# A change to a kernel

A Trainium2 kernel in Tile for eight cores. Each change is traced through the code before it is run; then its result is given, and at the end why.

## The inputs

From the reference program:

~~~python
D_MODEL = 1024
BATCH = 1
SEQ = 512
DEPTH = 1
D_A = 512
HEAD_DIM_A = 128
N_HEADS_A = D_A // HEAD_DIM_A
CHUNK_A = 64
N_HEADS_B = 8
HEAD_DIM_B = 64
D_B = N_HEADS_B * HEAD_DIM_B
IDX_HEADS = 8
IDX_DIM = 64
TOPK_MAX = 256
Q_BLOCK = 128
N_BUCKETS = 32
MAX_DISTANCE = 128
ALPHA = (2 * DEPTH) ** 0.25
BETA = (8 * DEPTH) ** -0.25
LN_EPS = 1e-5
RMS_EPS = 1e-6
SPLITS = [D_A, D_A, D_A, D_A, D_B, D_B, D_B, D_B, IDX_HEADS * IDX_DIM, IDX_DIM, IDX_HEADS, D_MODEL, D_MODEL]
N_IN = sum(SPLITS)
kernel_name = "hgrn2_dsa_gated_hybrid_deepnorm"
_drawn_inputs = setup_float32
def setup_float32(seed: int = 0) -> dict:
    key = jax.random.key(0)
    ks = jax.random.split(key, 12)
    f32 = jnp.float32
    x = jax.random.normal(ks[0], (BATCH, SEQ, D_MODEL), f32)
    w_in = jax.random.normal(ks[1], (DEPTH, D_MODEL, N_IN), f32) * D_MODEL ** -0.5
    b_in = jax.random.normal(ks[2], (DEPTH, N_IN), f32) * 0.02
    w_up_a = jax.random.normal(ks[3], (DEPTH, D_A, D_MODEL), f32) * (D_A ** -0.5) * BETA
    w_up_b = jax.random.normal(ks[4], (DEPTH, D_B, D_MODEL), f32) * (D_B ** -0.5) * BETA
    w_out = jax.random.normal(ks[5], (DEPTH, D_MODEL, D_MODEL), f32) * (D_MODEL ** -0.5) * BETA
    lb_logits = jax.random.normal(ks[6], (DEPTH, D_A), f32) * 0.5
    norm_a_g = 1.0 + 0.02 * jax.random.normal(ks[7], (DEPTH, D_A), f32)
    rel_bias = jax.random.normal(ks[8], (N_BUCKETS, N_HEADS_B), f32) * 0.5
    ln_g = 1.0 + 0.02 * jax.random.normal(ks[9], (DEPTH, D_MODEL), f32)
    ln_b = 0.02 * jax.random.normal(ks[10], (DEPTH, D_MODEL), f32)
    return {"x": x, "w_in": w_in, "b_in": b_in, "w_up_a": w_up_a, "w_up_b": w_up_b, "w_out": w_out,
            "lb_logits": lb_logits, "norm_a_g": norm_a_g, "rel_bias": rel_bias, "ln_g": ln_g, "ln_b": ln_b}
def setup_float32(seed=0):
    import zlib
    import numpy as np
    out = dict(_drawn_inputs(seed))
    spreads = {}
    factors = {'b_in': 8.0,
     'w_up_b': 2.876,
     'norm_a_g': 8.0,
     'rel_bias': 8.0,
     'ln_g': 2.845,
     'ln_b': 2.92}
    for name, (base, spread) in spreads.items():
        noise = np.random.default_rng([zlib.crc32(name.encode()), seed]).standard_normal(out[name].shape)
        drawn = base * np.exp(spread * noise) if base else spread * noise
        out[name] = __import__('jax').numpy.asarray(drawn.astype(out[name].dtype))
    for name, factor in factors.items():
        out[name] = (out[name] * factor).astype(out[name].dtype)
    return out
def setup_inputs():
    return {k: jnp.asarray(v).astype(jnp.bfloat16) for k, v in setup_float32(0).items()}
~~~

## The kernel

This version passes the check below. Lines that stand in the diff are not repeated here, as marked.

~~~python
import math
import numpy as np
import ml_dtypes
import concourse.bass as bass
from concourse import mybir
BF = mybir.dt.bfloat16
F32 = mybir.dt.float32
A = mybir.AluOpType
AF = mybir.ActivationFunctionType
AX = mybir.AxisListType
GROUPS = [list(range(8))]
ALPHA = 2.0 ** 0.25
BIG = -1e30
NEG = -3e38
def input_shard_spec():
    return {}
def _bucket(d):
    d = np.maximum(d, 0)
    df = np.maximum(d, 1).astype(np.float32)
    large = 16 + (np.log(df / np.float32(16)) / np.float32(math.log(128 / 16)) * np.float32(16)).astype(np.int32)
    large = np.minimum(large, 31)
    return np.where(d < 16, d, large)
def _consts():
# ... lines 24 to 30 stand in the diff
        mid = (t // B) * B + H
        for c in range(128):
            if c >= mid[c]:
# ... lines 34 to 43 stand in the diff
    oh[bk, np.arange(1024)] = 1
    cm = np.zeros((8, 128, 256), np.float32)
    for r in range(8):
        p = np.arange(128)
        half, hf, i = p // 64, (p % 64) // 32, p % 32
        pos = 256 * hf + 32 * r + i
        s = 256 * half[:, None] + np.arange(256)[None, :]
        cm[r] = np.where(s <= pos[:, None], 0.0, BIG)
# ... lines 52 to 58 stand in the diff
    out = outs[0]
    C = _consts()
    D = {k: nc.inline_tensor(np.ascontiguousarray(v), name="c_" + k) for k, v in C.items()}
    vhd = nc.vector.partition_id() % 2
    gpid = nc.gpsimd.partition_id()
    w_in = ins["w_in"][0].rearrange("(a p) n -> p a n", p=128)
    b_in = ins["b_in"]
    x = ins["x"][0]
    dma = nc.sync.dma_start
    pe, act, dve, pool = nc.tensor, nc.scalar, nc.vector, nc.gpsimd
# ... lines 69 to 76 stand in the diff
            return sb.tile(shape, dt, name=name)
        def PM(name, shape=(128, 512), dt=F32):
            return pm.tile(list(shape), dt, name=name, tag="pm")
        ident_t = T("ident", [128, 128])
        ident = ident_t[:]
        bqi = T("bqi", [128, 584])
# ... lines 83 to 90 stand in the diff
        dma(out=ident, in_=D["ident"][:, :])
        dma(out=wki[:], in_=w_in[:, :, 4608:4680])
        dma(out=bqi[0:1, :], in_=b_in[:, 4096:4680])
        spid = nc.scalar.partition_id()
# ... lines 95 to 109 stand in the diff
        jd = pid // 2
        act.preload_act_table_set("natural_log_exp_and_others")
        cm = T("cm", [128, 256])
        dma(out=cm[:], in_=D["cm"][bass.ds(pid, 1), :, :].rearrange("o p c -> (o p) c"))
        w4 = T("w4", [128, 4, 8, 128])
        w64 = T("w64", [128, 8, 4, 64])
        dma(out=w4[:, 1, :, :], in_=w_in[:, :, bass.ds(jd * 128 + 512, 128)])
        dma(out=bfi[0:1, :, :], in_=b_in[:, 512:1536].rearrange("o (s c) -> o s c", s=2)[:, :, bass.ds(jd * 128, 128)])
        def load_s(s):
            return dma(out=w4[:, s, :, :], in_=w_in[:, :, bass.ds(jd * 128 + 512 * s, 128)])
        def load_64(i, s):
            dma(out=w64[:, :, i, :], in_=w_in[:, :, bass.ds(pid * 64 + 2048 + 512 * s, 64)])
        def early_loads(after):
# ... lines 123 to 128 stand in the diff
                load_64(2, 0)
                load_64(3, 3)
                load_s(0)
# ... lines 132 to 138 stand in the diff
                dma(out=lrow[:, 1, :], in_=ins["ln_b"][0:1, :])
        lev = T("lev", [128, 1152])
# ... lines 141 to 147 stand in the diff
        wua = T("wua", [128, 4, 1024])
        wub = T("wub", [128, 4, 1024])
        wo = T("wo", [128, 8, 1024])
        upa = ins["w_up_a"][0].rearrange("(a p) d -> p a d", p=128)
        upb = ins["w_up_b"][0].rearrange("(a p) d -> p a d", p=128)
        wov = ins["w_out"][0].rearrange("(a p) d -> p a d", p=128)
        def late_load(tile, src, a, hold):
            act.copy(tile[0:1, a, 0:1], hold)
            dma(out=tile[:, a:a + 2, :], in_=src[:, a:a + 2, :])
        o1 = T("o1", [128, 512])
        pool.memset(o1[:], 1.0)
        qib = T("qib", [128, 4, 128])
        pool.memset(qib[:], 0.0)
        dm = T("dm", [128, 512])
# ... lines 162 to 170 stand in the diff
        lst = T("lst", [128, 129], F32)
        pool.memset(lst[:, 0:1], 3e38)
        pa = T("pa", [128, 2, 64])
        pb = T("pb", [128, 2, 64])
        for e in range(2):
            pool.tensor_copy(pa[:, e, :], ident[:, 0:64])
            pool.tensor_copy(pb[:, e, :], ident[:, 64:128])
        i2 = T("i2", [128, 64])
        pool.tensor_tensor(i2[:], ident[:, 0:64], ident[:, 64:128], A.add)
        nid = T("nid", [128, 128])
        pool.tensor_scalar(nid[:], ident, -1.0, None, A.mult)
        prv = T("prv", [128, 128])
        pool.tensor_copy(prv[:].rearrange("p (a i) -> p a i", i=32), ident.rearrange("p (a i) -> p a i", i=32)[:, :, ::-1])
        qz = T("qz", [128, 2, 8, 64])
# ... lines 185 to 195 stand in the diff
        tp = pt.tile([128, 4, 128], BF, name="tp", tag="tp")
        for k in range(4):
            pe.transpose(tp[:, k, :], xmy[:, k * 128:(k + 1) * 128], ident)
        xTm = T("xTm", [128, 8, 64])
        xo = xTm[:].rearrange("p (c k) m -> p k c m", c=2)
        xi = tp[:].rearrange("p k (c m) -> p k c m", c=2)
        dve.tensor_copy(xo[:, 0:2], xi[:, 0:2])
        act.copy(xo[:, 2:4], xi[:, 2:4])
        wki2 = T("wki2", [128, 8, 2, 64])
        bki2 = T("bki2", [128, 2, 64])
        for d in range(2):
            dve.tensor_copy(wki2[:, :, d, :], wki[:, :, 0:64])
            dve.tensor_copy(bki2[:, d, :], bqi[:, 512:576])
        ps = PM("ps", (128, 64))
        for k in range(8):
            pe.matmul(ps[:], lhsT=wki2[:, k].rearrange("p a b -> p (a b)"), rhs=xTm[:, k, :], start=(k == 0), stop=False)
        pe.matmul(ps[:], lhsT=bki2[:].rearrange("p a b -> p (a b)"), rhs=o1[:, 0:64], start=False, stop=True)
        kim = T("kim", [128, 64])
        act.copy(kim[:], ps[:])
        act.copy(w4[0:1, 2, 0, 0:1], kim[0:1, 0:1])
        kia = T("kia", [128, 8, 64])
        xTa = T("xTa", [128, 8, 512])
        with tc.collective(replica_groups=GROUPS, shared_outs=[kia[:]], sems=1, stream="ki") as cc:
            inc = cc.remote_dma_broadcast_einops(kia[:], kim[:], remote_sem=cc.sems[0], repeat="R p f -> S p R f")
            cc.wait_inc(cc.sems[0], inc, acquire=[kia[:]])
        with tc.collective(replica_groups=GROUPS, shared_outs=[xTa[:]], sems=1, stream="xT") as cc:
            inc = cc.remote_dma_broadcast_einops(xTa[:], xTm[:].rearrange("p k m -> p (k m)"), remote_sem=cc.sems[0], repeat="R p f -> S p R f")
            cc.wait_inc(cc.sems[0], inc, acquire=[xTa[:]])
        xt5 = xTa[:].rearrange("p r (k h i) -> p r k h i", k=8, h=2)
        def x_nat(k):
            return xt5[:, :, k, :, :].rearrange("p r h i -> p h r i")
        def x_rank(k):
            return xTa[:].rearrange("p r (k m) -> p r k m", k=8)[:, :, k, :]
        ps = PM("ps", (128, 4, 64))
        for c in range(4):
            for k in range(8):
                pe.matmul(ps[:, c, :], lhsT=wqi[:, k, c * 128:c * 128 + 128], rhs=xTm[:, k, :], start=(k == 0), stop=False)
            pe.matmul(ps[:, c, :], lhsT=bqi[:, c * 128:c * 128 + 128], rhs=o1[:, 0:64], start=False, stop=True)
        dve.tensor_copy(qib[0:64, :, 0:64], ps[0:64, :, :])
        act.copy(qib[64:128, :, 64:128], ps[64:128, :, :])
        ps = PM("ps", (64, 8))
        for k in range(8):
            pe.matmul(ps[:], lhsT=xTm[:, k, :], rhs=wki[:, k, 64:72], start=(k == 0), stop=False)
        lastw = pe.matmul(ps[:], lhsT=o1[:, 0:64], rhs=bqi[:, 576:584], start=False, stop=True)
        wsel = T("wsel", [128, 4], F32)
        psv = ps[:].rearrange("p (a b) -> p a b", b=2)
        dve.tensor_copy(wsel[0:64, :], psv[:, :, 0])
        dve.tensor_copy(wsel[64:128, :], psv[:, :, 1])
        wd = T("wd", [128, 4, 64])
# ... lines 245 to 251 stand in the diff
        for c in range(4):
            ps = PM("ps")
            pe.matmul(ps[:], lhsT=qib[:, c, :], rhs=kin, start=True, stop=True)
            if c % 2:
                lastrl = dve.tensor_scalar(rl[:, c, :], ps[:], 0.0, None, A.max)
            else:
                act.activation(rl[:, c, :], ps[:], AF.Relu)
        sc = pw.tile([128, 256], F32, name="sc", tag="sc")
        for h in range(2):
            o = sc[h * 64:h * 64 + 64, :]
            pe.matmul(o, lhsT=ident[:, h * 64:h * 64 + 64], rhs=cm[:], start=True, stop=False)
            for c in range(4):
                lastsc = pe.matmul(o, lhsT=wd[:, c, :], rhs=rl[:, c, h * 256:h * 256 + 256], start=False, stop=(c == 3))
        first = load_s(2)
        early_loads(first)
        xTh = T("xTh", [128, 8, 8, 32])
        with tc.issue_after(lastrl.ins):
          dve.tensor_copy(xTh[:].rearrange("p k r i -> p r k i"), xt5[:, :, :, bass.ds(vhd, 1), :].rearrange("p r k h i -> p r k (h i)"))
        wk = T("wk", [128, 256], F32)
        cur = sc
        for i in range(16):
            m8 = lst[:, 1 + 8 * i:9 + 8 * i]
            dve.max(m8, cur[:])
            if i < 15:
                dve.match_replace(wk[:], m8, cur[:], NEG)
            cur = wk
        lb = T("lb", [64, 129], F32)
        dve.tensor_copy(lb[:], lst[64:128, :])
        cand = T("cand", [64, 129], F32)
        dve.tensor_tensor(cand[:], lst[0:64, :], lb[:, ::-1], A.min)
        red = T("red", [64, 1], F32)
        dve.tensor_reduce(red[:], cand[:], AX.X, A.max)
        thr = T("thr", [128, 1], F32)
        for h in range(2):
            dve.tensor_scalar(thr[h * 64:h * 64 + 64, :], red[:], -1e29, None, A.max)
        pen = T("pen", [128, 256])
        penop = dve.tensor_scalar(pen[:], sc[:], thr[:], BIG, A.is_lt, A.mult)
        fhi = T("fhi", [128, 2, 128])
        flo = T("flo", [128, 2, 128])
        V = T("V", [128, 2, 128])
        hi = T("hi", [128, 2, 128])
        lo = T("lo", [128, 2, 128])
        sp = T("sp", [128, 2, 128], F32)
        lf = T("lf", [128, 2, 128], F32)
        fi = []
        with tc.issue_after(lastsc.ins):
            for n in range(2):
                ps = PM("ps", (128, 2, 128))
                for t in range(2):
                    for k in range(8):
                        pe.matmul(ps[:, t, :], lhsT=xTh[:, k, 4 * t:4 * t + 4, :].rearrange("p r i -> p (r i)"), rhs=w4[:, 1 + n, k, :], start=(k == 0), stop=False)
                    pe.matmul(ps[:, t, :], lhsT=o1[:, 0:128], rhs=bfi[:, n, :], start=False, stop=True)
                fi.append(ps)
# ... lines 305 to 317 stand in the diff
        for k in range(8):
            pe.matmul(ps[:], lhsT=w64[:, k, 0:2, :].rearrange("p a b -> p (a b)"), rhs=x_nat(k), start=(k == 0), stop=(k == 7))
        act.activation(kvt[:], ps[:], AF.Identity, bias=bcf[:, 0:1])
        for h in range(2):
            pool.tensor_copy(kv[h * 64:h * 64 + 64, 0:256], kvt[0:64, h * 256:h * 256 + 256])
        tp = pt.tile([128, 4, 64], BF, name="tp", tag="tp")
        for t in range(4):
            pe.transpose(tp[:, t, :], kvt[64:128, t * 128:t * 128 + 128], ident[64:128, 64:128])
        act.copy(kv[:, 256:512].rearrange("p (a b) -> p a b", a=4), tp[:])
        kva = T("kva", [128, 8, 512])
# ... lines 328 to 333 stand in the diff
            pe.matmul(ps[:], lhsT=relb[:], rhs=oh[:, h * 512:h * 512 + 512], start=True, stop=True)
            act.copy(rev[:, h * 512:h * 512 + 512], ps[:])
        dtab = dr.tile([8, 1024], BF, name="dtab")
        dma(out=dtab[:, :], in_=rev[:])
        for hp in range(2):
            for hf in range(2):
                off = (7 - pid) * 32 + (511 - 256 * hf - 224 - 31)
                n = 256 * (hf + 1)
# ... lines 342 to 483 stand in the diff
            cc.wait_inc(cc.sems[0], inc, acquire=[oad[:]])
        pool.tensor_copy(qz[0:64, 0, :, :], q2d[0:64, :, :])
        pool.tensor_copy(qz[64:128, 1, :, :], q2d[0:64, :, :])
        mx = T("mx", [128, 4], F32)
        sm = T("sm", [128, 4], F32)
# ... lines 489 to 516 stand in the diff
        oav = oad[:].rearrange("p (j h) i -> p j (h i)", h=2)
        for d in range(8):
            for c in range(4):
                pe.matmul(ua[:, d, :], lhsT=wua[:, c, d * 128:d * 128 + 128], rhs=oav[:, c, :], start=(c == 0), stop=(c == 3))
        ta = T("ta", [128, 512])
        dve.scalar_tensor_tensor(ta[:].rearrange("p (r f) -> p r f", r=4), a2d[:, 0:4, :], 1.0, ua[:].rearrange("p (r e) f -> p r (e f)", r=4), A.add, A.mult)
        ub = PM("ps", (128, 8, 64))
        for d in range(8):
            for c in range(4):
                pe.matmul(ub[:, d, :], lhsT=wub[:, c, d * 128:d * 128 + 128], rhs=obT[:, c, :], start=(c == 0), stop=(c == 3))
        mT = T("mT", [128, 8, 64])
        dve.scalar_tensor_tensor(mT[:].rearrange("p (r e) f -> p r (e f)", r=4), a2d[:, 4:8, :], 1.0, ub[:].rearrange("p (r e) f -> p r (e f)", r=4), A.add, A.mult)
        mTf = mT[:].rearrange("p a b -> p (a b)")
        dve.tensor_tensor(mTf, mTf, ta[:], A.add)
        lgb = []
        for n in range(2):
            ps = PM("ps")
            for c in range(2):
                pe.matmul(ps[c * 64:c * 64 + 64, :], lhsT=o1[0:1, 0:64], rhs=lrow[:, n, c * 512:c * 512 + 512], start=True, stop=True)
            t_ = T("lgb%d" % n, [128, 512])
            act.copy(t_[:], ps[:])
            lgb.append(t_)
        ps = PM("ps")
        for d in range(8):
            for c in range(2):
                pe.matmul(ps[c * 64:c * 64 + 64, :], lhsT=mT[:, d, :], rhs=wo[:, d, c * 512:c * 512 + 512], start=(d == 0), stop=(d == 7))
        rr = T("rr", [128, 512], F32)
        st = T("st", [128, 2], F32)
        junk = T("junk", [128, 512])
        dve.scalar_tensor_tensor(rr[:], xmy[:], 2.0 * ALPHA, ps[:], A.mult, A.add, accum_out=st[:, 0:1])
        act.activation(junk[:], rr[:], AF.Square, accum_out=st[:, 1:2])
        ps = PM("ps", (128, 2))
        pe.matmul(ps[:], lhsT=pair[:], rhs=st[:], start=True, stop=True)
        s2 = T("s2", [128, 4], F32)
# ... lines 551 to 558 stand in the diff
        dve.scalar_tensor_tensor(yo[:], nr[:], s2[:, 3:4], lgb[1][:], A.mult, A.add)
        ya = T("ya", [128, 8, 512])
        with tc.collective(replica_groups=GROUPS, shared_outs=[ya[:]], sems=1, stream="out") as cc:
            inc = cc.remote_dma_broadcast_einops(ya[:], yo[:], remote_sem=cc.sems[0], repeat="R p f -> S p R f")
            cc.wait_inc(cc.sems[0], inc, acquire=[ya[:]])
        ovw = out[0].rearrange("(h r i) (c d) -> h c i r d", h=2, r=8, c=2)
        for c in range(2):
            for hf in range(2):
                [nc.sync, nc.scalar][hf].dma_start(out=ovw[hf, c], in_=ya[c * 64 + hf * 32:c * 64 + hf * 32 + 32, :, :])
~~~

## The check

Each version is built for the chip and then run in the instruction-level simulator with its race detector on. The run must end, and the outputs must be finite and agree with the reference within bounds. A version can fail by a data race, a semaphore race, a deadlock, NaN or inf, wrong values, a read of memory that it has not written, or a refusal by the build. The simulator fills memory that was never written with NaN and refuses most reads of bytes that still belong to an earlier tile. Tile gives a tile its slot at its first write; tiles of one tag take their slots in the order in which the code first writes them, while other ready work may be reordered; a deadlock over slots is found when the kernel is built.

## Change 1, to the kernel above

~~~diff
--- before.py
+++ after.py
@@ -24,7 +24,7 @@
     bf = ml_dtypes.bfloat16
     t = np.arange(128)
     lev = np.zeros((128, 9, 128), np.float32)
-    msk = np.zeros((128, 8, 128), np.float32)
+    msk = np.zeros((128, 6, 32), np.float32)
     for L in range(7):
         H = 64 >> L
         B = 2 * H
@@ -34,10 +34,12 @@
                 lev[(t >= mid[c]) & (t <= c), L, c] = 1
             else:
                 lev[(t >= c) & (t < mid[c]), L, c] = 1
-        msk[:, L, :] = ((t[:, None] // B) == (t[None, :] // B)) & (t[:, None] < mid[:, None]) & (t[None, :] >= mid[None, :])
+        if L >= 2:
+            i, c = (t % 32)[:, None], np.arange(32)[None, :]
+            msk[:, L - 2, :] = (i // B == c // B) & (i % B < H) & (c % B >= H)
     lev[:, 7, :] = t[:, None] <= t[None, :]
     lev[:, 8, :] = t[:, None] >= t[None, :]
-    msk[:, 7, :] = t[:, None] == t[None, :]
+    msk[:, 5, :] = (t % 32)[:, None] == np.arange(32)[None, :]
     ident = np.eye(128, dtype=np.float32)
     oh = np.zeros((32, 1024), np.float32)
     bk = _bucket(511 - np.arange(1024))
@@ -52,7 +54,7 @@
     flag = np.zeros((8, 128, 1), np.float32)
     flag[1::2] = 1.0
     pair = ((t % 64)[:, None] == (t % 64)[None, :]).astype(np.float32) / 1024.0
-    return dict(lev=lev.reshape(128, 1152).astype(bf), msk=msk.reshape(128, 1024).astype(bf), ident=ident.astype(bf),
+    return dict(lev=lev.reshape(128, 1152).astype(bf), msk=msk.reshape(128, 192).astype(bf), ident=ident.astype(bf),
                 oh=oh.astype(bf), cm=cm.astype(bf), flag=flag, pair=pair)
 def kernel(tc, ins, outs):
     nc = tc.nc
@@ -69,8 +71,9 @@
     from contextlib import ExitStack
     with ExitStack() as es:
         sb = es.enter_context(tc.sbuf_pool(name="sb", bufs=1))
-        pt = es.enter_context(tc.psum_pool(name="pt", bufs=2))
-        pm = es.enter_context(tc.psum_pool(name="pm", bufs=4))
+        pt = es.enter_context(tc.psum_pool(name="pt", bufs=1))
+        pm = es.enter_context(tc.psum_pool(name="pm", bufs=3))
+        pl = es.enter_context(tc.psum_pool(name="pl", bufs=2))
         pw = es.enter_context(tc.psum_pool(name="pw", bufs=1))
         dr = es.enter_context(tc.tile_pool(name="dr", bufs=1, space=bass.MemoryType.DRAM))
         def T(name, shape, dt=BF):
@@ -83,8 +86,12 @@
         dve.memset(bqi[:], 0.0)
         bfi = T("bfi", [128, 2, 128])
         dve.memset(bfi[:], 0.0)
-        brc = T("brc", [128, 7])
+        br64 = T("br64", [1, 4, 64])
+        br4 = T("br4", [1, 4, 128])
+        bgt = T("bgt", [1, 2, 128])
+        gro = T("gro", [1, 128])
         bcf = T("bcf", [128, 7], F32)
+        bsc = T("bsc", [128, 7], F32)
         xmy = T("xmy", [128, 512])
         wki = T("wki", [128, 8, 72])
         wqi = T("wqi", [128, 8, 512])
@@ -95,15 +102,6 @@
         for c in range(2):
             v = x[bass.ds(spid * 32, 32), c * 512:c * 512 + 512]
             nc.scalar.dma_start(out=xmy[c * 64:c * 64 + 64, :], in_=bass.AP(x.tensor, v.offset, [[262144, 2], [1024, 32], [1, 512]]))
-        def bcol(p0, n, c, off):
-            nc.scalar.dma_start(out=brc[p0:p0 + n, c:c + 1], in_=b_in[:, bass.ds(off, n)].rearrange("o p -> p o"))
-        for p0, c, s0 in ((0, 0, 1), (64, 0, 2), (0, 1, 0), (64, 1, 3)):
-            bcol(p0, 64, c, spid * 64 + 2048 + 512 * s0)
-        bcol(0, 128, 2, spid // 2 * 128)
-        bcol(0, 128, 3, spid // 2 * 128 + 1536)
-        for d in range(2):
-            bcol(0, 128, 4 + d, spid * 256 + 4680 + 128 * d)
-        nc.scalar.dma_start(out=brc[:, 6:7], in_=ins["norm_a_g"][:, bass.ds(spid // 2 * 128, 128)].rearrange("o p -> p o"))
         for a in range(4):
             dma(out=wqi[:, 2 * a:2 * a + 2, :], in_=w_in[:, 2 * a:2 * a + 2, 4096:4608])
         pid = nc.sync.partition_id()
@@ -123,6 +121,11 @@
             with tc.issue_after(after.ins):
                 load_64(0, 1)
                 load_64(1, 2)
+                for i, q in enumerate((1, 2, 0, 3)):
+                    dma(out=br64[:, i, :], in_=b_in[:, bass.ds(pid * 64 + 2048 + 512 * q, 64)])
+                dma(out=br4[:], in_=b_in[:, 0:2048].rearrange("o (s c) -> o s c", s=4)[:, :, bass.ds(jd * 128, 128)])
+                dma(out=bgt[:].rearrange("o a b -> o (a b)"), in_=b_in[:, bass.ds(pid * 256 + 4680, 256)])
+                dma(out=gro[:], in_=ins["norm_a_g"][:, bass.ds(jd * 128, 128)])
                 dma(out=lev[:], in_=D["lev"][:, :])
                 dma(out=relb[:], in_=ins["rel_bias"][:, :])
                 dma(out=oh[:], in_=D["oh"][:, :])
@@ -132,7 +135,7 @@
                 for a in range(2):
                     dma(out=wgt[:, 4 * a:4 * a + 4, :], in_=w_in[:, 4 * a:4 * a + 4, bass.ds(pid * 256 + 4680, 256)])
                 load_s(3)
-                dma(out=msk[:], in_=D["msk"][:, :])
+                dma(out=msk[:].rearrange("p a b -> p (a b)"), in_=D["msk"][:, :])
                 dma(out=flag[:], in_=D["flag"][bass.ds(pid, 1), :, :].rearrange("o p c -> (o p) c"))
                 dma(out=pair[:], in_=D["pair"][:, :])
                 dma(out=lrow[:, 0, :], in_=ins["ln_g"][0:1, :])
@@ -141,7 +144,7 @@
         wgt = T("wgt", [128, 8, 256])
         relb = T("relb", [32, 8])
         oh = T("oh", [32, 1024])
-        msk = T("msk", [128, 1024])
+        msk = T("msk", [128, 6, 32])
         flag = T("flag", [128, 1], F32)
         pair = T("pair", [128, 128], F32)
         lrow = T("lrow", [1, 2, 1024])
@@ -162,9 +165,11 @@
         dve.memset(dm[:], 0.0)
         avg = T("avg", [128, 128])
         pool.memset(avg[:], 1.0 / 128)
-        qsc = T("qsc", [128, 1], F32)
-        pool.memset(qsc[0:64, :], 0.125)
-        pool.memset(qsc[64:128, :], 1.0)
+        pool.memset(bsc[:], 1.0)
+        pool.memset(bsc[0:64, 1:2], 0.125)
+        pool.memset(bsc[:, 4:6], 0.5)
+        P = T("P", [128, 2, 128])
+        pool.memset(P[:], 0.0)
         epr = T("epr", [128, 2], F32)
         pool.memset(epr[:, 0:1], 1e-6)
         pool.memset(epr[:, 1:2], 4e-5)
@@ -185,11 +190,6 @@
         pool.memset(qz[0:64, 1, :, :], 0.0)
         pool.memset(qz[64:128, 0, :, :], 0.0)
         bias = T("bias", [128, 4, 512])
-        pool.tensor_copy(bcf[:], brc[:])
-        pool.tensor_scalar(bcf[0:64, 1:2], bcf[0:64, 1:2], 0.125, None, A.mult)
-        pool.tensor_scalar(bcf[:, 4:6], bcf[:, 4:6], 0.5, None, A.mult)
-        for hp in range(2):
-            pool.memset(bias[hp * 64:hp * 64 + 32, :, 256:512], 0.0)
         dum = pw.tile([128, 512], F32, name="dum", tag="acc")
         for n in range(3):
             pe.matmul(dum[:], lhsT=dm[:, 0:128], rhs=dm[:], start=True, stop=True)
@@ -245,7 +245,7 @@
         for c in range(4):
             dve.tensor_scalar(wd[:, c, :], i2[:], wsel[:, c:c + 1], None, A.mult)
         with tc.issue_after(lastw.ins):
-          for n in range(9):
+          for n in range(4):
             pe.matmul(dum[:], lhsT=dm[:, 0:128], rhs=dm[:], start=True, stop=True)
         rl = T("rl", [128, 4, 512])
         kin = kia[:].rearrange("p r (h i) -> p h r i", h=2)
@@ -305,13 +305,20 @@
         fps = fi[0][:]
         act.activation(sp[:], fps, AF.Abs)
         act.activation(sp[:], sp[:], AF.Exp, scale=-1.0)
-        last_ln = act.activation(sp[:], sp[:], AF.Ln, bias=1.0)
+        act.activation(sp[:], sp[:], AF.Ln, bias=1.0)
         act.copy(fhi[:], fps)
         act.copy(V[:], fi[1][:])
         dve.scalar_tensor_tensor(lf[:], fps, 0.0, sp[:], A.min, A.subtract)
         dve.tensor_copy(hi[:], lf[:])
         dve.tensor_tensor(lo[:], lf[:], hi[:], A.subtract)
         dve.tensor_tensor(flo[:], fps, fhi[:], A.subtract)
+        ps = PM("ps", (128, 7))
+        one = o1[0:1, 0:1]
+        rows = [br64[:, 0:2, :].rearrange("o a b -> o (a b)"), br64[:, 2:4, :].rearrange("o a b -> o (a b)"),
+                br4[:, 0, :], br4[:, 3, :], bgt[:, 0, :], bgt[:, 1, :], gro[:]]
+        for c, row in enumerate(rows):
+            pe.matmul(ps[:, c:c + 1], lhsT=row, rhs=one, start=True, stop=True)
+        dve.tensor_tensor(bcf[:], ps[:], bsc[:], A.mult)
         kv = T("kv", [128, 512])
         kvt = T("kvt", [128, 512])
         ps = PM("ps")
@@ -328,6 +335,17 @@
         with tc.collective(replica_groups=GROUPS, shared_outs=[kva[:]], sems=1, stream="kv") as cc:
             inc = cc.remote_dma_broadcast_einops(kva[:], kv[:], remote_sem=cc.sems[0], repeat="R p f -> S p R f")
             cc.wait_inc(cc.sems[0], inc, acquire=[kva[:]])
+        q2s = T("q2s", [128, 8, 64])
+        q2d = T("q2d", [128, 8, 64])
+        ps = PM("ps", (128, 8, 64))
+        for k in range(8):
+            pe.matmul(ps[:], lhsT=w64[:, k, 2:4, :].rearrange("p a b -> p (a b)"), rhs=x_rank(k), start=(k == 0), stop=(k == 7))
+        act.activation(q2s[:], ps[:], AF.Identity, scale=bsc[:, 1:2], bias=bcf[:, 1:2])
+        with tc.collective(replica_groups=GROUPS, shared_outs=[q2d[:]], sems=1, stream="q2") as cc:
+            inc = cc.remote_dma_broadcast_einops(q2d[:], q2s[:], remote_sem=cc.sems[0], rearrange="R p S f -> S p R f")
+            cc.wait_inc(cc.sems[0], inc, acquire=[q2d[:]])
+        for a in range(2):
+            late_load(wua, upa, 2 * a, kv[0:1, 256:257])
         rev = T("rev", [8, 1024])
         for h in range(2):
             ps = PM("ps", (8, 512))
@@ -342,142 +360,136 @@
                 v = dtab[hp:hp + 1, bass.ds(off, n)]
                 src = bass.AP(v.tensor, v.offset, [[1, 32], [2048, 4], [1, n]])
                 dma(out=bias[hp * 64 + hf * 32:hp * 64 + hf * 32 + 32, :, 0:n], in_=src)
-        q2s = T("q2s", [128, 8, 64])
-        q2d = T("q2d", [128, 8, 64])
-        ps = PM("ps", (128, 8, 64))
-        for k in range(8):
-            pe.matmul(ps[:], lhsT=w64[:, k, 2:4, :].rearrange("p a b -> p (a b)"), rhs=x_rank(k), start=(k == 0), stop=(k == 7))
-        act.activation(q2s[:], ps[:], AF.Identity, scale=qsc[:], bias=bcf[:, 1:2])
-        with tc.collective(replica_groups=GROUPS, shared_outs=[q2d[:]], sems=1, stream="q2") as cc:
-            inc = cc.remote_dma_broadcast_einops(q2d[:], q2s[:], remote_sem=cc.sems[0], rearrange="R p S f -> S p R f")
-            cc.wait_inc(cc.sems[0], inc, acquire=[q2d[:]])
-        for a in range(2):
-            late_load(wua, upa, 2 * a, q2s[0:1, 0, 0:1])
         qT = T("qT", [128, 2, 128])
         ps = PM("ps", (128, 256))
         for k in range(8):
             pe.matmul(ps[:], lhsT=w4[:, 0, k, :], rhs=xTh[:, k].rearrange("p r i -> p (r i)"), start=(k == 0), stop=(k == 7))
         act.activation(qT[:].rearrange("p a b -> p (a b)"), ps[:], AF.Identity, bias=bcf[:, 2:3])
+        for a in range(2):
+            late_load(wub, upb, 2 * a, q2s[0:1, 0, 0:1])
         E = T("E", [128, 2, 9, 128])
         kh = T("kh", [128, 3, 128])
         dc = T("dc", [128, 1], F32)
-        if True:
-            ps = PM("ps", (128, 3, 128))
-            sf = lev[:, 1024:1152]
-            for n, (b, extra) in enumerate([(0, False), (0, True), (1, False)]):
-                mm = [(sf, hi, b), (sf, lo, b), (nid[:], fhi, b), (nid[:], flo, b)]
-                if extra:
-                    mm += [(o1[:, 0:128], hi, 1), (o1[:, 0:128], lo, 1)]
-                for e, (m, z, bb) in enumerate(mm):
-                    pe.matmul(ps[:, n, :], lhsT=m, rhs=z[:, bb, :], start=(e == 0), stop=(e == len(mm) - 1))
-            act.activation(kh[:], ps[:], AF.Exp)
-            pss = PM("ps", (128, 2, 128))
-            pe.matmul(pss[:, 0, :], lhsT=kh[:, 1, :], rhs=V[:, 0, :], start=True, stop=False)
-            pe.matmul(pss[:, 0, :], lhsT=kh[:, 2, :], rhs=V[:, 1, :], start=False, stop=True)
-            pe.matmul(pss[:, 1, :], lhsT=kh[:, 0, :], rhs=V[:, 0, :], start=True, stop=True)
-            snd = T("snd", [128, 128])
-            act.copy(snd[:], pss[:, 0, :])
-            psb = T("psb", [128, 128], F32)
-            act.copy(psb[:], pss[:, 1, :])
-            for a in range(2):
-                late_load(wo, wov, 2 * a, snd[0:1, 0:1])
-            Sg = T("Sg", [128, 8, 128])
-            with tc.collective(replica_groups=GROUPS, shared_outs=[Sg[:]], sems=1, stream="S") as cc:
-                inc = cc.remote_dma_broadcast_einops(Sg[:], snd[:], remote_sem=cc.sems[0], repeat="R p f -> S p R f")
-                cc.wait_inc(cc.sems[0], inc, acquire=[Sg[:]])
-            ps8 = PM("ps", (128, 2, 128))
+        ps = PM("ps", (128, 3, 128))
+        sf = lev[:, 1024:1152]
+        for n, (b, extra) in enumerate([(0, False), (0, True), (1, False)]):
+            mm = [(sf, hi, b), (sf, lo, b), (nid[:], fhi, b), (nid[:], flo, b)]
+            if extra:
+                mm += [(o1[:, 0:128], hi, 1), (o1[:, 0:128], lo, 1)]
+            for e, (m, z, bb) in enumerate(mm):
+                pe.matmul(ps[:, n, :], lhsT=m, rhs=z[:, bb, :], start=(e == 0), stop=(e == len(mm) - 1))
+        act.activation(kh[:], ps[:], AF.Exp)
+        pss = PM("ps", (128, 2, 128))
+        pe.matmul(pss[:, 0, :], lhsT=kh[:, 1, :], rhs=V[:, 0, :], start=True, stop=False)
+        pe.matmul(pss[:, 0, :], lhsT=kh[:, 2, :], rhs=V[:, 1, :], start=False, stop=True)
+        pe.matmul(pss[:, 1, :], lhsT=kh[:, 0, :], rhs=V[:, 0, :], start=True, stop=True)
+        snd = T("snd", [128, 128])
+        act.copy(snd[:], pss[:, 0, :])
+        psb = T("psb", [128, 128])
+        act.copy(psb[:], pss[:, 1, :])
+        for a in range(4):
+            late_load(wo, wov, 2 * a, snd[0:1, 0:1])
+        Sg = T("Sg", [128, 8, 128])
+        with tc.collective(replica_groups=GROUPS, shared_outs=[Sg[:]], sems=1, stream="S") as cc:
+            inc = cc.remote_dma_broadcast_einops(Sg[:], snd[:], remote_sem=cc.sems[0], repeat="R p f -> S p R f")
+            cc.wait_inc(cc.sems[0], inc, acquire=[Sg[:]])
+        ps8 = PM("ps", (128, 2, 128))
+        for b in range(2):
+            for e, (m, z) in enumerate([(ident, hi), (ident, lo), (nid[:], fhi), (nid[:], flo)]):
+                pe.matmul(ps8[:, b, :], lhsT=z[:, b, :], rhs=m, start=(e == 0), stop=(e == 3))
+        act.activation(E[:, :, 8, :], ps8[:], AF.Exp)
+        for h in range(2):
             for b in range(2):
-                for h in range(2):
-                    ps = PM("ps", (128, 4, 128))
-                    pf = ps[:].rearrange("p a b -> p (a b)")
-                    pe.matmul(pf, lhsT=hi[:, b, :], rhs=lev[:, h * 512:h * 512 + 512], start=True, stop=False)
-                    for l in range(4):
-                        L = 4 * h + l
-                        if L == 7:
-                            continue
-                        H = 64 >> L
-                        o = ps[:, l, :].rearrange("p (n t h) -> p n t h", t=2, h=H)[:, :, 0, :]
-                        rh = nid[:].rearrange("p (n t h) -> p n t h", t=2, h=H)[:, :, 0, :]
-                        for z in (fhi, flo):
-                            pe.matmul(o, lhsT=z[:, b, :], rhs=rh, start=False, stop=False)
-                    pe.matmul(pf, lhsT=lo[:, b, :], rhs=lev[:, h * 512:h * 512 + 512], start=False, stop=True)
-                    act.activation(E[:, b, 4 * h:4 * h + 4, :], ps[:], AF.Exp)
-                    if h == 1 and b == 0:
-                        act.activation(dc[:], ps[:, 3, 127:128], AF.Exp)
-                for e, (m, z) in enumerate([(ident, hi), (ident, lo), (nid[:], fhi), (nid[:], flo)]):
-                    pe.matmul(ps8[:, b, :], lhsT=z[:, b, :], rhs=m, start=(e == 0), stop=(e == 3))
-            last_E = act.activation(E[:, :, 8, :], ps8[:], AF.Exp)
+                ps = PM("ps", (128, 4, 128))
+                pf = ps[:].rearrange("p a b -> p (a b)")
+                pe.matmul(pf, lhsT=hi[:, b, :], rhs=lev[:, h * 512:h * 512 + 512], start=True, stop=False)
+                for l in range(4):
+                    L = 4 * h + l
+                    if L == 7:
+                        continue
+                    H = 64 >> L
+                    o = ps[:, l, :].rearrange("p (n t h) -> p n t h", t=2, h=H)[:, :, 0, :]
+                    rh = nid[:].rearrange("p (n t h) -> p n t h", t=2, h=H)[:, :, 0, :]
+                    for z in (fhi, flo):
+                        pe.matmul(o, lhsT=z[:, b, :], rhs=rh, start=False, stop=False)
+                pe.matmul(pf, lhsT=lo[:, b, :], rhs=lev[:, h * 512:h * 512 + 512], start=False, stop=True)
+                act.activation(E[:, b, 4 * h:4 * h + 4, :], ps[:], AF.Exp)
+                if h == 1 and b == 0:
+                    act.activation(dc[:], ps[:, 3, 127:128], AF.Exp)
         for L in range(7):
             H = 64 >> L
             ev = E[:, :, L, :].rearrange("p b (n t h) -> p b n t h", t=2, h=H)[:, :, :, 1, :]
             qv = qT[:].rearrange("p b (n t h) -> p b n t h", t=2, h=H)[:, :, :, 1, :]
             pool.tensor_tensor(ev, ev, qv, A.mult)
         pool.tensor_tensor(E[:, :, 7, :], E[:, :, 7, :], qT[:], A.mult)
-        Pm = T("Pm", [128, 2, 8, 128])
+        pr = PM("ps", (128, 2, 96))
         for b in range(2):
-            for h in range(2):
-                pg = PM("ps", (128, 4, 128))
-                for l in range(4):
-                    L = 4 * h + l
-                    lh = E[:, b, L, :] if L < 7 else E[:, b, 8, :]
-                    rh = E[:, b, L, :] if L < 7 else qT[:, b, :]
-                    pe.matmul(pg[:, l, :], lhsT=lh, rhs=rh, start=True, stop=True)
-                mk = msk[:, h * 512:h * 512 + 512].rearrange("p (a b) -> p a b", a=4)
-                if b == 0:
-                    act.copy(Pm[:, b, 4 * h:4 * h + 4, :], pg[:])
-                    pool.tensor_tensor(Pm[:, b, 4 * h:4 * h + 4, :], Pm[:, b, 4 * h:4 * h + 4, :], mk, A.mult)
-                else:
-                    with tc.issue_after(penop.ins):
-                        dve.tensor_tensor(Pm[:, b, 4 * h:4 * h + 4, :], pg[:], mk, A.mult)
+            pe.matmul(pr[0:64, b, 0:64], lhsT=E[:, b, 0, 0:64], rhs=E[:, b, 0, 64:128], start=True, stop=True)
+            for s0 in (0, 64):
+                pe.matmul(pr[s0:s0 + 32, b, 64:96], lhsT=E[:, b, 1, s0:s0 + 32], rhs=E[:, b, 1, s0 + 32:s0 + 64], start=True, stop=True)
+        act.copy(P[0:64, :, 64:128], pr[0:64, :, 0:64])
+        for s0 in (0, 64):
+            act.copy(P[s0:s0 + 32, :, s0 + 32:s0 + 64], pr[s0:s0 + 32, :, 64:96])
+        pg = PM("ps", (128, 2, 6, 32))
+        for b in range(2):
+            for l in range(6):
+                for g in range(4):
+                    c = slice(32 * g, 32 * g + 32)
+                    lh, rh = (E[:, b, 2 + l, c], E[:, b, 2 + l, c]) if l < 5 else (E[:, b, 8, c], qT[:, b, c])
+                    pe.matmul(pg[c, b, l, :], lhsT=lh, rhs=rh, start=True, stop=True)
+        Dm = T("Dm", [128, 2, 6, 32])
+        act.copy(Dm[:], pg[:])
+        pool.tensor_tensor(Dm[:], Dm[:], msk[:].unsqueeze(1).broadcast_to((128, 2, 6, 32)), A.mult)
+        pool.tensor_tensor(Dm[:, :, 0:3, :], Dm[:, :, 0:3, :], Dm[:, :, 3:6, :], A.add)
+        pool.tensor_tensor(Dm[:, :, 0, :], Dm[:, :, 0, :], Dm[:, :, 1, :], A.add)
+        for g in range(4):
+            c = slice(32 * g, 32 * g + 32)
+            pool.tensor_tensor(P[c, :, c], Dm[c, :, 0, :], Dm[c, :, 2, :], A.add)
         Sb = T("Sb", [128, 2, 128])
-        pool.tensor_scalar(Sb[:, 0, :].unsqueeze(1), Sg[:, bass.ds(gpid // 2 * 2, 1), :], flag[:], None, A.mult)
-        s1 = T("s1", [128, 128], F32)
-        pool.tensor_scalar(s1[:], Sb[:, 0, :], dc[:], None, A.mult)
-        lastS = pool.tensor_tensor(Sb[:, 1, :], s1[:], psb[:], A.add)
+        act.activation(Sb[:, 0, :].unsqueeze(1), Sg[:, bass.ds(spid // 2 * 2, 1), :], AF.Copy, scale=flag[:])
+        act.activation(Sb[:, 1, :], Sb[:, 0, :], AF.Copy, scale=dc[:])
+        oT = pw.tile([128, 2, 128], F32, name="oT", tag="acc")
+        for b in range(2):
+            pe.matmul(oT[:, b, :], lhsT=V[:, b, :], rhs=P[:, b, :], start=True, stop=False)
+            if b:
+                pe.matmul(oT[:, b, :], lhsT=psb[:], rhs=E[:, b, 7, :], start=False, stop=False)
+            pe.matmul(oT[:, b, :], lhsT=Sb[:, b, :], rhs=E[:, b, 7, :], start=False, stop=True)
+        oTf = oT[:].rearrange("p a b -> p (a b)")
+        zr = T("zr", [128, 256])
+        zu = T("zu", [128, 256], F32)
+        zm = T("zm", [128, 256], F32)
+        zsg = T("zsg", [128, 256])
+        ps = PM("ps", (128, 256))
+        for k in range(8):
+            pe.matmul(ps[:], lhsT=w4[:, 3, k, :], rhs=xTh[:, k].rearrange("p r i -> p (r i)"), start=(k == 0), stop=(k == 7))
+        act.activation(zr[:], ps[:], AF.Identity, bias=bcf[:, 3:4])
+        act.activation(zu[:], zr[:], AF.Abs)
+        act.activation(zu[:], zu[:], AF.Exp, scale=-1.0)
+        act.activation(zu[:], zu[:], AF.Ln, bias=1.0)
+        pool.tensor_scalar(zm[:], zr[:], 0.0, None, A.min)
+        pool.tensor_tensor(zm[:], zm[:], zu[:], A.subtract)
+        act.activation(zsg[:], zm[:], AF.Exp)
+        pool.tensor_tensor(zsg[:], zsg[:], zr[:], A.mult)
         a2s = T("a2s", [128, 8, 128])
         a2d = T("a2d", [128, 8, 128])
-        zsg = T("zsg", [128, 256])
-        zbx = T("zbx", [128, 4, 64])
-        zv = q2d[:].rearrange("p (j h) m -> p j h m", h=2)
-        with tc.issue_after(last_E.ins):
-            for d in range(2):
-                ps = PM("ps", (128, 8, 64))
-                for k in range(8):
-                    pe.matmul(ps[:], lhsT=wgt[:, k, d * 128:d * 128 + 128], rhs=x_rank(k), start=(k == 0), stop=(k == 7))
-                act.activation(a2s[:, :, 64 * d:64 + 64 * d], ps[:], AF.Tanh, scale=0.5, bias=bcf[:, 4 + d:5 + d])
-            ps = PM("ps", (128, 256))
+        for d in range(2):
+            ps = PM("ps", (128, 8, 64))
             for k in range(8):
-                pe.matmul(ps[:], lhsT=w4[:, 3, k, :], rhs=xTh[:, k].rearrange("p r i -> p (r i)"), start=(k == 0), stop=(k == 7))
-            act.activation(zsg[:], ps[:], AF.Silu, bias=bcf[:, 3:4])
-            for e in range(2):
-                zz = act.activation(zbx[e * 64:e * 64 + 64, :, :], zv[64:128, :, e, :], AF.Silu)
-            with tc.issue_after(zz.ins):
-                last_silu = act.preload_act_table_set("natural_log_exp_and_others")
-        with tc.issue_after(lastS.ins):
-            with tc.collective(replica_groups=GROUPS, shared_outs=[a2d[:]], sems=1, stream="a2") as cc:
-                inc = cc.remote_dma_broadcast_einops(a2d[:], a2s[:], remote_sem=cc.sems[0], rearrange="R p S f -> S p R f")
-                cc.wait_inc(cc.sems[0], inc, acquire=[a2d[:]])
-        for a in range(2):
-            late_load(wub, upb, 2 * a, a2s[0:1, 0, 0:1])
-        oT = pw.tile([128, 2, 128], F32, name="oT", tag="acc")
-        for b in range(2):
-            for L in range(8):
-                pe.matmul(oT[:, b, :], lhsT=V[:, b, :], rhs=Pm[:, b, L, :], start=(L == 0), stop=False)
-            pe.matmul(oT[:, b, :], lhsT=Sb[:, b, :], rhs=E[:, b, 7, :], start=False, stop=True)
-        oTf = oT[:].rearrange("p a b -> p (a b)")
+                pe.matmul(ps[:], lhsT=wgt[:, k, d * 128:d * 128 + 128], rhs=x_rank(k), start=(k == 0), stop=(k == 7))
+            act.activation(a2s[:, :, 64 * d:64 + 64 * d], ps[:], AF.Identity, scale=0.5, bias=bcf[:, 4 + d:5 + d])
+        with tc.collective(replica_groups=GROUPS, shared_outs=[a2d[:]], sems=1, stream="a2") as cc:
+            inc = cc.remote_dma_broadcast_einops(a2d[:], a2s[:], remote_sem=cc.sems[0], rearrange="R p S f -> S p R f")
+            cc.wait_inc(cc.sems[0], inc, acquire=[a2d[:]])
         sq = T("sq", [128, 256])
         act.activation(sq[:], oTf, AF.Square)
         ps = PM("ps", (128, 256))
         pe.matmul(ps[:], lhsT=avg[:], rhs=sq[:], start=True, stop=True)
         rm = T("rm", [128, 256], F32)
-        with tc.issue_after(last_silu.ins):
-            act.activation(rm[:], ps[:], AF.Ln, bias=epr[:, 0:1])
-            act.activation(rm[:], rm[:], AF.Exp, scale=-0.5)
+        act.activation(rm[:], ps[:], AF.Ln, bias=epr[:, 0:1])
+        rme = act.activation(rm[:], rm[:], AF.Exp, scale=-0.5)
         pool.tensor_tensor(rm[:], rm[:], zsg[:], A.mult)
         oas = T("oas", [128, 8, 32])
         dve.scalar_tensor_tensor(oas[:].rearrange("p a b -> p (a b)"), oTf, bcf[:, 6:7], rm[:], A.mult, A.mult)
-        for a in range(2):
-            late_load(wo, wov, 4 + 2 * a, oas[0:1, 0, 0:1])
         oad = T("oad", [128, 8, 32])
         with tc.collective(replica_groups=GROUPS, shared_outs=[oad[:]], sems=1, stream="oa") as cc:
             inc = cc.remote_dma_broadcast_einops(oad[:], oas[:], remote_sem=cc.sems[0], rearrange="R p S f -> S p R f")
@@ -489,28 +501,35 @@
         rv = T("rv", [128, 4], F32)
         Pr = T("Pr", [128, 4, 512])
         PT = T("PT", [128, 4, 4, 128])
-        ov = pw.tile([128, 4, 64], F32, name="ov", tag="acc")
-        penb = pen[:]
+        ov = pw.tile([128, 4, 64], F32, name="ov", tag="sc")
         for p in range(4):
-            ps = PM("ps")
+            ps = pl.tile([128, 512], F32, name="lg", tag="lg")
             pe.matmul(ps[:], lhsT=prv[:], rhs=bias[:, p, :], start=True, stop=False)
             for th in range(2):
                 for e in range(2):
                     pe.matmul(ps[e * 64:e * 64 + 64, th * 256:th * 256 + 256], lhsT=qz[:, th, 2 * p + e, :], rhs=kva[:, 2 * p + e, 0:256], start=False, stop=False)
-            pe.matmul(ps[:, 0:256], lhsT=pa[:].rearrange("p a b -> p (a b)"), rhs=penb, start=False, stop=False)
-            pe.matmul(ps[:, 256:512], lhsT=pb[:].rearrange("p a b -> p (a b)"), rhs=penb, start=False, stop=True)
+            pe.matmul(ps[:, 0:256], lhsT=pa[:].rearrange("p a b -> p (a b)"), rhs=pen[:], start=False, stop=False)
+            pe.matmul(ps[:, 256:512], lhsT=pb[:].rearrange("p a b -> p (a b)"), rhs=pen[:], start=False, stop=True)
             dve.tensor_reduce(mx[:, p:p + 1], ps[:], AX.X, A.max, negate=True)
-            with tc.issue_after(last_silu.ins):
-                act.activation(Pr[:, p, :], ps[:], AF.Exp, bias=mx[:, p:p + 1], accum_out=sm[:, p:p + 1])
+            lexp = act.activation(Pr[:, p, :], ps[:], AF.Exp, bias=mx[:, p:p + 1], accum_out=sm[:, p:p + 1])
             dve.reciprocal(rv[:, p:p + 1], sm[:, p:p + 1])
             dve.tensor_scalar(Pr[:, p, :], Pr[:, p, :], rv[:, p:p + 1], None, A.mult)
-            tp = pt.tile([128, 4, 128], BF, name="tp", tag="tp")
+            tp = PM("tp", (128, 4, 128), BF)
             for t in range(4):
                 pe.transpose(tp[:, t, :], Pr[:, p, t * 128:t * 128 + 128], ident)
             (dve.tensor_copy if p == 2 else act.copy)(PT[:, p, :, :], tp[:])
             for e in range(2):
                 for t in range(4):
                     pe.matmul(ov[e * 64:e * 64 + 64, p, :], lhsT=kva[:, 2 * p + e, 256 + 64 * t:320 + 64 * t], rhs=PT[:, p, t, e * 64:e * 64 + 64], start=(t == 0), stop=(t == 3))
+        zbx = T("zbx", [128, 4, 64])
+        zv = q2d[:].rearrange("p (j h) m -> p j h m", h=2)
+        with tc.issue_after(lexp.ins), tc.issue_after(rme.ins):
+            for e in range(2):
+                act.activation(zbx[e * 64:e * 64 + 64, :, :], zv[64:128, :, e, :], AF.Silu)
+            for d in range(2):
+                zz = act.activation(a2d[:, 4 * d:4 * d + 4, :], a2d[:, 4 * d:4 * d + 4, :], AF.Tanh)
+            with tc.issue_after(zz.ins):
+                last_silu = act.preload_act_table_set("natural_log_exp_and_others")
         obT = T("obT", [128, 4, 64])
         dve.tensor_tensor(obT[:], ov[:], zbx[:], A.mult)
         ua = PM("ps", (128, 8, 64))
@@ -551,8 +570,9 @@
         dve.tensor_copy(s2[:, 0:2], ps[:])
         dve.scalar_tensor_tensor(s2[:, 2:3], s2[:, 0:1], s2[:, 0:1], s2[:, 1:2], A.mult, A.subtract)
         dve.tensor_scalar(s2[:, 2:3], s2[:, 2:3], 0.0, None, A.min)
-        act.activation(s2[:, 3:4], s2[:, 2:3], AF.Ln, bias=epr[:, 1:2], scale=-1.0)
-        act.activation(s2[:, 3:4], s2[:, 3:4], AF.Exp, scale=-0.5)
+        with tc.issue_after(last_silu.ins):
+            act.activation(s2[:, 3:4], s2[:, 2:3], AF.Ln, bias=epr[:, 1:2], scale=-1.0)
+            act.activation(s2[:, 3:4], s2[:, 3:4], AF.Exp, scale=-0.5)
         nr = T("nr", [128, 512], F32)
         dve.scalar_tensor_tensor(nr[:], rr[:], s2[:, 0:1], lgb[0][:], A.subtract, A.mult)
         yo = T("yo", [128, 512])
~~~

### Trace

1. The diff, hunk by hunk:
- Constants: `msk` becomes `(128, 6, 32)`, with levels 2 to 6 plus a diagonal.
- Pools: `pt` 1, `pm` 3, new `pl` 2, `pw` unchanged with two tags.
- Bias rows: `br64`, `br4`, `bgt`, `gro` replace `brc`; new `bsc`. Their DMAs move to the sync queue in `early_loads`.
- Memsets: `qsc` goes; `bsc` and `P` are added.
- After `bias = T(...)`: the `brc` copies and the loop `pool.memset(bias[hp * 64:hp * 64 + 32, :, 256:512], 0.0)` are removed.
- Dummy matmuls go from 9 to 4.
- `bcf` is made by seven K=1 matmuls.
- The q2 block moves ahead of `rev`; the late loads move.
- Branch A: `psb` becomes bf16, `ps8` moves earlier, the E loop is reordered, and `pr`, `pg`, `Dm`, `P` replace `Pm`.
- `Sb` moves to the scalar engine; Silu is rebuilt from Exp and Ln; Tanh is applied after the a2 exchange.
- Attention: logits use tag `lg`, `ov` uses tag `sc`, `tp` uses tag `pm`. Silu and Tanh come after `lexp` and `rme`; the final Ln and Exp come after `last_silu`.

2. PSUM space. Before: 2 + 4 + 2 (`acc`, `sc`) = 8 banks. After: 1 + 3 + 2 + 2 = 8. The Trainium skill gives 8 banks of 2 KiB. `pr` is 2·96·4 = 768 B, `pg` is 2·6·32·4 = 1536 B, and a bf16 `tp` is 1024 B, so each fits a bank.

3. Does `pm` with 3 slots deadlock? `fi[0]`, `fi[1]` and the `bcf` tile take three. The next is the `kvt` tile, which waits for one of them. The readers of `fi[0]` (Abs, `fhi`, `lf`, `flo`) need no further `pm` tile, so it is freed. `ps8` is now written in full and read before the E loop starts, so it no longer spans the loop. `ua` and `ub` are held together with at most one more. The rms tile waits for `oT`, which needs `Sb`, which needs the S exchange; nothing there waits for the later `tp` tiles. `pt` has two tiles in all, and the first is drained by the `xTm` copies. `ov` takes `sc`'s slot after `penop`, which depends on no attention work. No cycle appears.

4. Bias columns. `enumerate((1, 2, 0, 3))` with rows `0:2` and `2:4` gives (1,2) for column 0 and (0,3) for column 1, matching the removed `bcol` calls. `br4[:, 0]` starts at jd·128 and `br4[:, 3]` at 1536 + jd·128, as before. `bgt` halves are at 4680 and 4808. `bsc` holds 0.125 on partitions 0 to 63 of column 1, 0.5 in columns 4 and 5, and 1.0 elsewhere. Each matmul is a single-shot group on its own column, so the bit clearing loses no sum. VectorE reads one PSUM operand and one SBUF operand, which is legal.

5. The new `P`. At L=0 the mask is rows 0 to 63, columns 64 to 127: `P[0:64, :, 64:128]` from `pr[0:64, :, 0:64]`. At L=1, s0=0 fills rows 0:32, columns 32:64, and s0=64 fills rows 64:96, columns 96:128. Levels 2 to 6 and the diagonal lie in 32-wide blocks: `pg[c, b, l, :]` for g = 0 to 3 starts at partitions 0, 32, 64 and 96, all valid column tiles. The adds form 0+3, 1+4, 2+5, then 0+1, then +2, so six planes are summed. All other positions are written by `pool.memset(P[:], 0.0)`. Every element of `pr` and `pg` that is read has been written.

6. State. Before, `Sb[:, 1]` was `dc`·`Sb[:, 0]` + `psb`; now the `psb` term is its own matmul for b=1, which is the same sum. `Sg` is indexed with `spid` on the scalar engine, the engine that owns that register value. Could b=1's `start=True` clear b=0's open group in `oT`? Both are TensorE writes to one bank of one tensor, kept in queue order, and b=0's `stop=True` comes first in code.

7. Silu as z·exp(min(z,0) − ln(1+exp(−|z|))) is z·sigmoid(z). Tanh of the exchanged 0.5x+0.5b differs only by a bf16 rounding. `a2d` is rewritten after its `wait_inc` with `acquire`, and its readers `ta` and `mT` come later in code. `zbx` is written before `obT` reads it.

8. Late loads. `wua` gets a = 0, 2; `wub` a = 0, 2; `wo` a = 0, 2, 4, 6. Each slice of two covers its tile completely, so removing the `oas`-held loads leaves no hole. The holds `kv`, `q2s` and `snd` are written before.

9. The removed `bias` memset. Who now writes `bias[hp*64 : hp*64+32, :, 256:512]`? The only remaining writer is `dma(out=bias[hp * 64 + hf * 32:hp * 64 + hf * 32 + 32, :, 0:n], in_=src)` with `n = 256 * (hf + 1)`.
- hp=0, hf=0: partitions 0 to 31, columns 0 to 255.
- hp=0, hf=1: partitions 32 to 63, columns 0 to 511.
- hp=1, hf=0: partitions 64 to 95, columns 0 to 255.
- hp=1, hf=1: partitions 96 to 127, columns 0 to 511.

So 64 partitions × 4 × 256 elements have no writer. The new memsets cover `bsc` and `P`, not `bias`; the `bias = T("bias", [128, 4, 512])` line stays alone. The pool has `bufs=1` and the tile its own name, so nothing fills it earlier.

10. Is that hole read? `pe.matmul(ps[:], lhsT=prv[:], rhs=bias[:, p, :], start=True, stop=False)` takes all 128 partitions and all 512 columns, at p=0 already. Those positions are in the causal future and `pen` adds −1e30 there, but that does not repair NaN: the contraction over 128 partitions multiplies the hole by zeros of `prv`, and 0·NaN is NaN, so columns 256 to 511 would be NaN on every output row. Then `Pr`, `ov` and the output would follow. The read is unconditional on every core and schedule.

11. Weighing. Slots, indices and algebra of the rebuilt parts close on the printed lines; whether the builder takes `broadcast_to` or a Copy with a pointer scale is not shown. The certain fault is the first logits matmul at p=0 reading never-written bytes of `bias`. The NaN that would follow is a consequence of that read, so the forecast is a read of unwritten memory.

Verdict before the run: it reads memory that it has not written, or goes out of bounds (chance of passing: 4 in 100).

### Result

The version read memory that it had not written, or went out of bounds.

~~~text
concourse.bass_interp.WorkerFailure: Worker process crashed during simulation: 1 (exit code 1), 2 (exit code 1), 3 (exit code 1), 4 (exit code 1), 5 (exit code 1), 6 (exit code 1), 7 (exit code 1), 8 (exit code 1)
Worker 1 raised RuntimeError: Attempt to read data for sbuf tensor bias_193 (id: 45) accessed memory that's partially uninitialized
(The other workers' errors are in this exception's `raised`, and on stderr.)
~~~

## Trying a fix

Steps 9 and 10 found this fault: the message's sbuf tensor bias_193 is the tile `bias`, and "partially uninitialized" fits partitions 0 to 31 and 64 to 95, columns 256 to 511, which lost their `pool.memset`. The first logits matmul reads them; the two memsets have to come back.

~~~diff
--- before.py
+++ after.py
@@ -191,4 +191,6 @@
         pool.memset(qz[64:128, 0, :, :], 0.0)
         bias = T("bias", [128, 4, 512])
+        for hp in range(2):
+            pool.memset(bias[hp * 64:hp * 64 + 32, :, 256:512], 0.0)
         dum = pw.tile([128, 512], F32, name="dum", tag="acc")
         for n in range(3):
~~~

The two memsets and the four DMAs together write all 128 partitions and 512 columns of `bias`, so the matmul with `prv` reads only written bytes, and no slot or byte of space is added. What remains is a second fault that the crash hid: the rebuilt `P`, or the later Silu and Tanh. The kernel was already built and simulated as far as the logits, which speaks against a deadlock. Chance of passing: 85 in 100.

The patched version passed the check.

The pass confirms the missing writer as the fault and shows that no second fault hid behind it in this check; the patched version was not run on a chip. The patch cures the fault: it puts back only the two memsets, adds no order beyond the DMAs and reads of `bias`, and keeps the rest of the change.

## Why change 1 failed

The deciding rule is that a matmul may not read bytes never written, even where a later term masks them; it comes from the check's statement. Before the change, the memset loop wrote the part of `bias` that the DMAs with `hf` = 0 leave out.

On a chip (not run) the matmul would take whatever SBUF held. `prv` multiplies other rows' leftovers by zero, and `pen` puts about -1e30 on these columns, so ordinary finite leftovers would likely vanish; NaN or infinite leftovers would spoil the outputs. Harm depends on the leftovers.

The trace in hindsight. The forecast was right. Steps 9 and 10 decided it and hold: the first lists the DMA regions and the second finds the unconditional read.

Recounted: the eight banks before and after, 768 B, 1536 B and 1024 B, the six planes, and the 64 × 4 × 256 hole all hold.

The patched version passes with every other line unchanged, so step 11's doubt about `broadcast_to` and the Copy with a pointer scale is settled for build and simulator, as are step 3's slot question and the algebra of steps 5 to 7 within the check's bounds.

To carry over. When a change deletes a memset or any other write to a tile, list the regions of that tile that the remaining writers fill, trip by trip, and compare them with every later read, even if a mask is added afterwards.
